# A change to a kernel

A Trainium2 kernel in Tile. Each change is traced through the code before it is run; then its result is given, and at the end why.

## The inputs

From the reference program:

~~~python
D_MODEL = 2048
BATCH = 1
SEQ = 256
DEPTH = 2
N_MEM = 256
NUM_MIXERS = 2
N_A = (DEPTH + 1) // 2
N_B = DEPTH // 2
MIX_WIDTH = (3 * D_MODEL) // 4
XA_HEADS = 4
XA_WIDTH = D_MODEL - MIX_WIDTH
XA_DIM = XA_WIDTH // XA_HEADS
HGRN_HEAD_DIM = 128
HGRN_HEADS = MIX_WIDTH // HGRN_HEAD_DIM
GLA_HEADS = 4
GLA_KEY_WIDTH = MIX_WIDTH // 2
GLA_DK = GLA_KEY_WIDTH // GLA_HEADS
GLA_DV = MIX_WIDTH // GLA_HEADS
GLA_GATE_RANK = 16
GLA_GATE_NORMALIZER = 16.0
CHUNK = 64
D_FF = ((8 * D_MODEL // 3 + 255) // 256) * 256
EPS = 1e-6
HGRN_IN = 4 * MIX_WIDTH + XA_WIDTH
GLA_IN = 2 * GLA_KEY_WIDTH + 2 * MIX_WIDTH + GLA_GATE_RANK + XA_WIDTH
kernel_name = "hgrn2_gla_interleaved_memxattn_trunk"
_drawn_inputs = setup_inputs
def setup_inputs(seed: int = 0) -> dict:
    key = jax.random.key(seed)
    ks = jax.random.split(key, 20)
    f32 = jnp.float32
    def nrm(k, shape, scale):
        return jax.random.normal(k, shape, f32) * scale
    def gain(k, shape):
        return 1.0 + 0.02 * jax.random.normal(k, shape, f32)
    return {
        "x": jax.random.normal(ks[0], (BATCH, SEQ, D_MODEL), f32),
        "mem": jax.random.normal(ks[1], (BATCH, N_MEM, D_MODEL), f32),
        "norm_mix": gain(ks[2], (DEPTH, D_MODEL)),
        "norm_ffn": gain(ks[3], (DEPTH, D_MODEL)),
        "norm_mem": gain(ks[4], (D_MODEL,)),
        "norm_final": gain(ks[5], (D_MODEL,)),
        "hgrn_w_in": nrm(ks[6], (N_A, D_MODEL, HGRN_IN), D_MODEL ** -0.5),
        "hgrn_lb_logits": nrm(ks[7], (N_A, MIX_WIDTH), 0.5),
        "hgrn_onorm": gain(ks[8], (N_A, HGRN_HEAD_DIM)),
        "gla_w_in": nrm(ks[9], (N_B, D_MODEL, GLA_IN), D_MODEL ** -0.5),
        "gla_w_gk": nrm(ks[10], (N_B, GLA_GATE_RANK, GLA_KEY_WIDTH), GLA_GATE_RANK ** -0.5),
        "gla_b_gk": nrm(ks[11], (N_B, GLA_KEY_WIDTH), 0.01),
        "gla_onorm": gain(ks[12], (N_B, GLA_DV)),
        "w_mem_kv": nrm(ks[13], (DEPTH, D_MODEL, 2 * XA_WIDTH), D_MODEL ** -0.5),
        "w_out": nrm(ks[14], (DEPTH, D_MODEL, D_MODEL), D_MODEL ** -0.5),
        "w_gate_up": nrm(ks[15], (DEPTH, D_MODEL, 2 * D_FF), D_MODEL ** -0.5),
        "w_down": nrm(ks[16], (DEPTH, D_FF, D_MODEL), D_FF ** -0.5),
    }
def setup_inputs(seed=0):
    import zlib
    import numpy as np
    out = dict(_drawn_inputs(seed))
    spreads = {}
    factors = {'norm_ffn': 2.727,
     'norm_mem': 8.0,
     'norm_final': 7.528,
     'hgrn_onorm': 4.132,
     'gla_b_gk': 25.355,
     'gla_onorm': 40.937}
    for name, (base, spread) in spreads.items():
        noise = np.random.default_rng([zlib.crc32(name.encode()), seed]).standard_normal(out[name].shape)
        drawn = base * np.exp(spread * noise) if base else spread * noise
        out[name] = __import__('jax').numpy.asarray(drawn.astype(out[name].dtype))
    for name, factor in factors.items():
        out[name] = (out[name] * factor).astype(out[name].dtype)
    return out
~~~

## The kernel

This version passes the check below. Parts that the changes do not touch are left out, as marked.

~~~python
from contextlib import ExitStack
import numpy as np
import concourse.bass as bass
import concourse.tile as tile
from concourse import mybir
from concourse._compat import with_exitstack
F32 = mybir.dt.float32
F32R = mybir.dt.float32r
BF16 = mybir.dt.bfloat16
U8 = mybir.dt.uint8
AF = mybir.ActivationFunctionType
ALU = mybir.AluOpType
AX = mybir.AxisListType
P = 128
T = 256
NT = T // P
D = 2048
KT = D // P
NQ = KT // 4
MIX = 1536
XA = 512
XH = 4
DFF = 5632
GR = 16
DK = 192
DV = 384
EPS = 1e-6
LEVELS = (1, 2, 4, 8, 16, 32, 64)
@with_exitstack
def trunk_kernel(ctx: ExitStack, tc: tile.TileContext, x, mem, norm_mix, norm_ffn, norm_mem,
# ... lines 31 to 33 left out
    const = ctx.enter_context(tc.tile_pool(name="const", bufs=1))
    wts = ctx.enter_context(tc.tile_pool(name="wts", bufs=1))
    away = ctx.enter_context(tc.tile_pool(name="away", bufs=1, space=bass.MemoryType.DRAM))
    opp = ctx.enter_context(tc.tile_pool(name="opp", bufs=8))
    work = ctx.enter_context(tc.tile_pool(name="work", bufs=1))
    small = ctx.enter_context(tc.tile_pool(name="small", bufs=4))
    psum = ctx.enter_context(tc.tile_pool(name="psum", bufs=8, space=bass.MemoryType.PSUM))
    def bank(name):
        return psum.tile([P, 512], F32, tag="bank", name=name)
    mm_ps = aux_ps = bank
    ident = const.tile([P, P], F32, name="ident")
# ... lines 45 to 47 left out
    for q, tg in enumerate(("F", "K", "Q", "sc")):
        mtok.append(work.tile([P, NT, 512], F32, tag=tg, name=f"mtok{q}"))
    def load_mem(q):
        nc.sync.dma_start(out=mtok[q], in_=mem_v[:, :, q * 512:(q + 1) * 512])
    load_mem(0)
    mrow = work.tile([P, P], F32, tag="T", name="mrow")
    nc.gpsimd.memset(mrow, 0.0)
    nc.sync.dma_start(out=mrow[0:KT, :], in_=norm_mem.rearrange("(k p) -> k p", p=P))
    prow = work.tile([P, P], F32, tag="scx", name="prow")
    nc.gpsimd.memset(prow, 0.0)
    h = const.tile([P, NT, D], F32, name="h")
    mask = const.tile([P, len(LEVELS) + 1, 64], U8, name="mask")
    mhalf = const.tile([P, 32], F32, name="mhalf")
    nc.vector.memset(mhalf, -0.5)
    gm = const.tile([P, KT], F32, name="gm")
# ... lines 63 to 65 left out
    pv = const.tile([P, P], F32, name="pv")
# ... lines 67 to 72 left out
    lbt = const.tile([P, 4, 12], F32, name="lbt")
    lb = lbt[:, 2, :]
    oml = lbt[:, 3, :]
    def load_x(i):
        x_v = x[0].rearrange("(t p) d -> p t d", p=P)
        nc.sync.dma_start(out=h[:, :, i * 512:(i + 1) * 512], in_=x_v[:, :, i * 512:(i + 1) * 512])
    def load_params():
# ... lines 80 to 86 left out
        for r0, src in rows:
            nc.sync.dma_start(out=prow[r0:r0 + src.shape[0], :], in_=src)
        bgk = gla_b_gk[0].rearrange("(h c) -> h c", c=DK)
        nc.sync.dma_start(out=prow[77:81, :], in_=bgk[:, 0:P])
        nc.sync.dma_start(out=prow[81:85, 0:DK - P], in_=bgk[:, P:DK])
        maskf = work.tile([P, len(LEVELS) + 1, 64], F32, tag="Q", name="maskf")
        nc.sync.dma_start(out=maskf, in_=c_mask)
# ... lines 94 to 106 left out
        def __init__(self, engine):
            self.engine = engine
        def __getattr__(self, name):
            func = getattr(self.engine, name)
            def issue(*args, **kwargs):
                ins = func(*args, **kwargs)
                if Engine.kept:
                    tc.keep_in_program_order(ins)
                return ins
            return issue
    pe, ve, ac = Engine(nc.tensor), Engine(nc.vector), Engine(nc.scalar)
    waiting = []
    def due(key, work):
        waiting.append((key, len(waiting), work))
        waiting.sort(key=lambda w: w[0])
    def mark(key):
        while waiting and waiting[0][0] <= key:
            waiting.pop(0)[2]()
    def rstd(ss, n, dim, name):
        v = small.tile([P, 8], F32, tag="rv", name=f"{name}_v")
        r = small.tile([P, 8], F32, tag="rr", name=f"{name}_r")
        ve.tensor_scalar(out=v[:, 0:n], in0=ss, scalar1=1.0 / dim, scalar2=EPS, op0=ALU.mult, op1=ALU.add)
        nc.gpsimd.tensor_tensor(out=r[:, 0:n], in0=v[:, 0:n], in1=mhalf[:, 0:n], op=ALU.pow)
        return r
    def square_sum(src, acc, name):
        junk = work.tile([P, 512], BF16, tag="junk", name=f"junk_{name}")
        ac.activation(out=junk[:, 0:src.shape[1]], in_=src, func=AF.Square, accum_out=acc)
    class Quad:
        def __init__(self, tag, name):
            self.h = opp.tile([P, 4, T], F32R, tag=tag, name=f"{name}h")
            self.l = opp.tile([P, 4, T], F32R, tag=tag, name=f"{name}l")
        def x(self, k, t):
            return self.h[:, k, t * P:(t + 1) * P], self.l[:, k, t * P:(t + 1) * P]
        def put(self, k, n, ps, gain=None):
            ho = self.h[:, k:k + n, :].rearrange("p k t -> p (k t)")
            lo = self.l[:, k:k + n, :].rearrange("p k t -> p (k t)")
            if gain is None:
                ac.activation(out=ho, in_=ps, func=AF.Copy)
                ve.tensor_tensor(out=lo, in0=ps, in1=ho.bitcast(F32), op=ALU.subtract)
            else:
                ac.activation(out=ho, in_=ps, func=AF.Copy, scale=gain)
                ve.scalar_tensor_tensor(out=lo, in0=ps, scalar=gain, in1=ho.bitcast(F32),
                                               op0=ALU.mult, op1=ALU.subtract)
    def transposes(srcs, name):
        ps = aux_ps(name)
        turns(ps, [src(t) for src in srcs for t in range(NT)])
        return ps
    def turns(ps, srcs):
        for i, src in enumerate(srcs):
            pe.matmul(ps[:, i * P:(i + 1) * P], src, ident, start=i == 0, stop=i == len(srcs) - 1,
                             is_transpose=True, skip_group_check=True)
    def make_quad(quad, src, gains, same=False):
        for j in range(2):
            ps = transposes([lambda t, k=2 * j + i: src(k, t) for i in range(2)], f"tp_{quad.h.name}{j}")
            if gains is None or same:
                quad.put(2 * j, 2, ps, gains(0) if gains else None)
            else:
                for i in range(2):
                    quad.put(2 * j + i, 1, ps[:, i * T:(i + 1) * T], gains(2 * j + i))
        return quad
    pending = []
    def later(*pieces):
        pending.extend(pieces)
    def step():
        if pending:
            piece = pending.pop(0)
            if piece:
                piece()
    def flush():
        while pending:
            step()
    n_w = [0]
    def side(shape, name):
        return wts.tile(shape, F32, tag="parts", name=name, bufs=6)
    def new_raw():
        i = n_w[0]
        n_w[0] += 1
        return i, wts.tile([P, 4, 512], F32, tag="raw", name=f"raw{i}", bufs=3)
    def split(src, name, by=2):
        n, m = src.shape[1:]
        if n == 1:
            both = wts.tile([P, 2, 1, 512], F32R, tag="part", name=f"parts{name}", bufs=2)
        else:
            both = wts.tile([P, 2, 2, 512], F32R, tag="parts", name=f"parts{name}", bufs=6)
        for k in range(0, n, by):
            j = min(k + by, n)
            ac.copy(out=both[:, 0, k:j, 0:m], in_=src[:, k:j, :])
            ve.tensor_tensor(out=both[:, 1, k:j, 0:m], in0=src[:, k:j, :],
                                    in1=both[:, 0, k:j, 0:m].bitcast(F32), op=ALU.subtract)
        return [(both[:, 0, k, 0:m], both[:, 1, k, 0:m]) for k in range(n)]
    def weights(w, k0, nk, c0, n):
        i, raw = new_raw()
        m = 1 if i == 0 else nk
        for j in range(0, nk, m):
            nc.sync.dma_start(out=raw[:, j:j + m, 0:n],
                              in_=w[(k0 + j) * P:(k0 + j + m) * P, c0:c0 + n].rearrange("(k p) c -> p k c", p=P))
        return [p for k in range(0, nk, 2) for p in split(raw[:, k:k + 2, 0:n], f"{i}_{k}", 1 if i == 0 else 2)]
    def project(quads, order, w, c0, n, name, parts=None, prep=None, by_tile=None, onto=None, key=None):
        parts = parts or [(0, n)]
        ps = [[mm_ps(f"{name}_{i}_{t}") for t in range(NT)] for i in range(len(parts))]
        if by_tile is None:
            groups = [([qi], range(NT)) for qi in range(len(order))]
        else:
            groups = [(range(len(order)), [t]) for t in range(NT)]
        got = {}
        for qis, ts in groups:
            for qi in qis:
# ... lines 214 to 216 left out
                if qi not in got:
                    got[qi] = weights(w, 4 * q, 4, c0, n)
                    if key is not None:
                        mark(key + qi)
                    if onto and qi == 0:
                        for t in range(NT):
                            ac.copy(out=ps[0][t], in_=onto(t))
                for k, (hi, lo) in enumerate(got[qi]):
                    if key is None and (k == 2 or (k == 0 and qi > 0)):
                        step()
                    first = qi == 0 and k == 0 and not onto
                    last = qi == len(order) - 1 and k == 3
                    for t in ts:
                        xh, xl = quads[q].x(k, t)
                        for i, (o, m) in enumerate(parts):
                            acc = ps[i][t][:, 0:m]
                            free = dict(skip_group_check=True) if onto else {}
                            pe.matmul(acc, xh, hi[:, o:o + m], start=first, stop=False, **free)
                            pe.matmul(acc, xh, lo[:, o:o + m], start=False, stop=False, **free)
                            pe.matmul(acc, xl, hi[:, o:o + m], start=False, stop=last, **free)
            if by_tile is not None:
                by_tile(ts[0], ps[0][ts[0]])
        return ps if len(parts) > 1 else ps[0]
    PAIRS = "SSOSSOSB"
    HOMES = (("hq", "hq"),) * 4 + (("F", "K"), ("T", "sc"), ("Q", None), ("v", "gate"))
    FACTORS = {"S": ("x10", "x00", "x01", "x11", "s", "d0", "u", "z"), "O": ("x10", "x00", "x01", "x11", "d0", "d1"),
               "B": ("x10", "x00", "x01", "x11", "s", "d0", "u", "z", "d1")}
    class Forms:
        def __init__(self, p, name):
# ... lines 246 to 249 left out
            if tl is None:
                both = work.tile([P, 2, n, P], F32R, tag=th, name=f"{name}hl")
                self.h, self.l = both[:, 0], both[:, 1]
            else:
                pool = opp if th == "hq" else work
                self.h = pool.tile([P, n, P], F32R, tag=th, name=f"{name}h")
                self.l = pool.tile([P, n, P], F32R, tag=tl, name=f"{name}l")
            self.name = name
        def get(self, name):
            i = self.names.index(name)
            return self.h[:, i, :], self.l[:, i, :]
        def put(self, ps, gains):
            g = work.tile([P, 8, P], F32, tag="stg", name=f"{self.name}g", bufs=2)
            for k in range(2):
                ac.activation(out=g[:, 2 * k:2 * k + 2, :], in_=ps[:, 2 * k * P:(2 * k + 2) * P].rearrange(
                    "p (a t) -> p a t", t=P), func=AF.Copy, scale=gains[k])
            tt = ve.tensor_tensor
            def parts(i, j, n):
                ac.copy(out=self.h[:, i:i + n, :], in_=g[:, j:j + n, :])
                tt(out=self.l[:, i:i + n, :], in0=g[:, j:j + n, :], in1=self.h[:, i:i + n, :].bitcast(F32), op=ALU.subtract)
# ... lines 270 to 282 left out
    TIMES = {"S": (1,) * 7, "O": (0, 2, 2, 2, 2, 0, 0), "H": (0, 2, 2, 2, 1, 0, 1)}
    def load_pair(raw, w, p, c0, c1, n):
        for j, c in ((slice(0, 4, 3), c0), (slice(1, 3), c1)):
            nc.sync.dma_start(out=raw[:, j, 0:n],
                              in_=w[2 * p * P:(2 * p + 2) * P, c:c + n].rearrange("(k p) c -> p k c", p=P))
    def seven(i, raw, between=None):
        n = raw.shape[2]
        tt = ve.tensor_tensor
# ... lines 291 to 300 left out
    class Pair:
        MORE = ("s", "d0", "u", "z")
        def __init__(self, name, more):
            self.main = opp.tile([P, 2, 4, P], F32R, tag="hq", name=f"{name}x")
            self.more = opp.tile([P, 2, 4, P], F32R, tag="tq", name=f"{name}m") if more else None
            self.name = name
        def x(self, k, t):
            return self.main[:, 0, 2 * k + t, :], self.main[:, 1, 2 * k + t, :]
        def get(self, name):
            if name in self.MORE:
                i = self.MORE.index(name)
                return self.more[:, 0, i, :], self.more[:, 1, i, :]
            return self.x(int(name[2]), int(name[1]))
        def put(self, ps, gains):
            v = ps.rearrange("p (a t) -> p a t", t=P)
            if self.more is None:
                for k in range(2):
                    a = slice(2 * k, 2 * k + 2)
                    ac.activation(out=self.main[:, 0, a, :], in_=v[:, a, :], func=AF.Copy, scale=gains[k])
                    ve.scalar_tensor_tensor(out=self.main[:, 1, a, :], in0=v[:, a, :], scalar=gains[k],
                                                   in1=self.main[:, 0, a, :].bitcast(F32), op0=ALU.mult, op1=ALU.subtract)
                return
            g = work.tile([P, 8, P], F32, tag="stg", name=f"{self.name}g", bufs=2)
            for k in range(2):
                a = slice(2 * k, 2 * k + 2)
                ac.activation(out=g[:, a, :], in_=v[:, a, :], func=AF.Copy, scale=gains[k])
            tt = ve.tensor_tensor
            ve.scalar_tensor_tensor(out=g[:, 4, :], in0=g[:, 1, :], scalar=-1.0, in1=g[:, 3, :],
# ... lines 329 to 335 left out
    class Pairs:
        def __init__(self, a, b):
            self.pairs = a, b
        def x(self, k, t):
            return self.pairs[k // 2].x(k % 2, t)
    def project_two(pairs, plan, w, c0, c1, n, name, give, view=lambda ps: ps):
        ps, out = {}, []
        sevens, plains = iter(range(len(PAIRS))), iter(range(plan.count("S"), len(PAIRS)))
        left = {b: plan.count("S") * (b < 8) + 2 * plan.count("-") * (b in (2, 3, 4, 8)) for b in range(1, 9)}
        def product(b, left_factor, right):
            first = b not in ps
            if first:
                ps[b] = bank(f"{name}p{b}")
            left[b] -= 1
            (xh, xl), (hi, lo) = left_factor, right
            acc = ps[b][:, 0:n]
            pe.matmul(acc, xh, hi, start=first, stop=False)
            pe.matmul(acc, xh, lo, start=False, stop=False)
            pe.matmul(acc, xl, hi, start=False, stop=left[b] == 0)
        def add(to, b, other):
            ve.tensor_tensor(out=to, in0=view(ps[b][:, 0:n]), in1=other, op=ALU.add)
        def early():
            l, r = give()
            out.extend((l(0), l(1), r(0), r(1)))
            s0, s1, e1, e0 = out
            ac.copy(out=s0, in_=view(ps[1][:, 0:n]))
            add(e1, 6, s0)
            add(s1, 7, e1)
            add(e0, 5, s1)
            add(e1, 5, e1)
        for at, kind in enumerate(plan):
            i, raw = new_raw()
            if kind == "S":
                p = next(sevens)
                load_pair(raw, w, p, c0, c1, n)
                todo = seven(i, raw[:, :, 0:n])
                last = at == plan.rindex("S")
                for b in (1, 6, 7, 5, 2, 4, 3) if last else (3, 2, 1, 5, 7, 6, 4):
                    product(b, pairs[p].get(todo[b][0]), todo[b][1])
                if last and at == len(plan) - 1:
                    early()
                elif len(pending) > MANY:
                    step()
                continue
            p = next(plains)
            load_pair(raw, w, p, c0, c1, n)
            b00, b01 = split(raw[:, 0:2, 0:n], f"{i}a")
            b11, b10 = split(raw[:, 2:4, 0:n], f"{i}b")
            if at > 0 and at == plan.rindex("S") + 1:
                early()
            for k, (lf, rt) in enumerate(((b00, b01), (b10, b11))):
                step()
                for b, t, right_factor in ((2, 0, lf), (4, 1, lf), (8, 1, rt), (3, 0, rt)):
                    if b == 8 and len(pending) > MANY:
                        step()
                    product(b, pairs[p].x(k, t), right_factor)
        for to, b in zip(out, (2, 4, 3, 8)):
            add(to, b, to)
    def project_halves(forms, kinds, w, c0, c1, name, key, keep):
        left = {b: sum(TIMES[kind][b - 1] for kind in kinds) for b in range(1, 8)}
        ps = {}
        def product(b, left_factor, right):
            first = b not in ps
            if first:
                ps[b] = bank(f"{name}p{b}")
            left[b] -= 1
            (xh, xl), (hi, lo) = left_factor, right
            pe.matmul(ps[b], xh, hi, start=first, stop=False)
            pe.matmul(ps[b], xh, lo, start=False, stop=False)
            pe.matmul(ps[b], xl, hi, start=False, stop=left[b] == 0)
        for p, kind in enumerate(kinds):
# ... lines 407 to 411 left out
            if kind == "S":
                todo = seven(i, raw, lambda: mark(key + p))
                for b in (1, 2, 6, 7, 5, 4, 3) if last else (1, 3, 2, 5, 7, 6, 4):
                    product(b, x(todo[b][0]), todo[b][1])
            else:
                b00, b01 = split(raw[:, 0:2, :], f"{i}a")
                mark(key + p)
                b11, b10 = split(raw[:, 2:4, :], f"{i}b")
                todo = [[(2, "x00", b00), (5, "x10", b01), (4, "x10", b00), (3, "d0", b01)]]
                if kind == "O":
                    todo.append([(2, "x01", b10), (5, "x11", b11), (4, "x11", b10), (3, "d1", b11)])
                else:
                    ve.tensor_tensor(out=raw[:, 3, :], in0=raw[:, 3, :], in1=raw[:, 2, :], op=ALU.subtract)
                    e1, = split(raw[:, 3:4, :], f"{i}c")
                    todo.append([(2, "x01", b10), (3, "x01", b11), (7, "x11", b11), (4, "x11", e1)])
                todo = [m for ms in zip(*todo) for m in ms] if last else todo[0] + todo[1]
                for b, f, right in todo:
                    product(b, x(f), right)
            step()
        return ps
    SEVEN = 3
    MANY = 12
    def h_quad(hq, q, gain, ss, name, queue=later, sevens=SEVEN):
        for t in range(NT):
            square_sum(h[:, t, q * 512:(q + 1) * 512], ss[:, t, q:q + 1], f"{name}{q}{t}")
        def turn():
            both = []
            for p in (2 * q, 2 * q + 1):
                both.append(Pair(f"{name}{p}", p < sevens))
                ps = transposes([lambda t, c=(2 * p + k) * P: h[:, t, c:c + P] for k in range(2)], f"tp_{name}{p}")
                both[-1].put(ps, [gain[:, 2 * p + k:2 * p + k + 1] for k in range(2)])
            hq[q] = Pairs(*both)
            hq.setdefault("pairs", {}).update({2 * q: both[0], 2 * q + 1: both[1]})
        queue(turn)
    def h_forms(forms, n, gain, ss, name):
        for t in range(NT):
            square_sum(h[:, t, n * 512:(n + 1) * 512], ss[:, t, n:n + 1], f"{name}{n}{t}")
        def turn(p):
            forms[p] = Forms(p, f"{name}{p}")
            ps = aux_ps(f"tp_{name}{p}")
            turns(ps, [h[:, t, (2 * p + k) * P:(2 * p + k + 1) * P] for t, k in ((1, 0), (0, 0), (0, 1), (1, 1))])
            forms[p].put(ps, [gain[:, 2 * p + k:2 * p + k + 1] for k in range(2)])
        later(lambda: turn(2 * n), lambda: turn(2 * n + 1))
    def h_scale(ss, name):
        red = small.tile([P, NT], F32, tag="hred", name=f"{name}_red")
        ve.reduce_sum(out=red, in_=ss, axis=AX.X)
        return rstd(red, NT, D, name)
    def new_ss(name):
        return small.tile([P, NT, NQ], F32, tag="hss", name=name)
    def add_h(ps, c0, n):
        for t in range(NT):
            hs = h[:, t, c0:c0 + n]
            ve.tensor_tensor(out=hs, in0=ps[t][:, 0:n], in1=hs, op=ALU.add)
    memq = []
    def prep_mem(q):
        if q > 0:
            load_mem(q)
        memq.append(make_quad(Quad("tq", f"mem{q}"), lambda k, t: mtok[q][:, t, k * P:(k + 1) * P],
                              lambda k: g_mem[:, 4 * q + k:4 * q + k + 1]))
    def mem_scale():
        mss = small.tile([P, NT, 4], F32, tag="mss", name="mss", bufs=1)
        for q in range(NQ):
            for t in range(NT):
                square_sum(mtok[q][:, t, :], mss[:, t, q:q + 1], f"m{q}{t}")
        mred = small.tile([P, NT], F32, tag="mred", name="mred", bufs=1)
        ve.reduce_sum(out=mred, in_=mss, axis=AX.X)
        return rstd(mred, NT, D, "rm")
    kT, vm = [], []
    for l in range(2):
        kv = side([P, 2, XH * T], f"kv{l}")
        kT.append(kv[:, 0, :].rearrange("p (h t) -> p h t", t=T))
        vm.append(kv[:, 1, :].rearrange("p (m c) -> p m c", c=XA))
        ps = project(memq, range(NQ), w_mem_kv[l], 0, XA, f"mk{l}", prep=prep_mem if l == 0 else None)
        if l == 0:
            rm = mem_scale()
        ks = work.tile([P, NT, XA], F32, tag="stg", name=f"ks{l}", bufs=2)
        for t in range(NT):
            ac.activation(out=ks[:, t, :], in_=ps[t], func=AF.Copy, scale=rm[:, t:t + 1])
        def turn_keys(l=l, ks=ks):
            for j in range(2):
                tp = transposes([lambda t, c=2 * j + i: ks[:, t, c * P:(c + 1) * P] for i in range(2)], f"tk{l}{j}")
                ve.tensor_copy(kT[l][:, 2 * j:2 * j + 2, :].rearrange("p h t -> p (h t)"), tp)
        later(turn_keys)
        ps = project(memq, range(NQ), w_mem_kv[l], XA, XA, f"mv{l}", prep=load_x if l == 0 else None)
        if l == 0:
            load_params()
            hq, ss, first_turns = {}, new_ss("ss_x"), []
            for q in range(NQ):
                h_quad(hq, q, g_mix[0], ss, "hx", later if q > 1 else first_turns.append)
        for t in range(NT):
            ac.activation(out=vm[l][:, t, :], in_=ps[t], func=AF.Copy, scale=rm[:, t:t + 1])
    kv_out = away.tile([P, 2, XH * T], F32, name="kv_out")
    later(lambda: nc.scalar.dma_start(out=kv_out, in_=kv))
    def attention(l, ps, r, yq):
        xs = work.tile([P, NT, XA], F32, tag="stg", name=f"xs{l}", bufs=2)
        for t in range(NT):
            for c0, src in ps[t]:
                ac.activation(out=xs[:, t, c0:c0 + src.shape[1]], in_=src, func=AF.Copy, scale=r[:, t:t + 1])
        scale = float(P) ** -0.5
        st = {}
        def turn_queries():
            st["xT"] = xT = work.tile([P, XH, T], F32, tag="Q", name=f"xT{l}")
            for j in range(2):
                tp = transposes([lambda t, c=2 * j + i: xs[:, t, c * P:(c + 1) * P] for i in range(2)], f"tx{l}{j}")
                ve.tensor_copy(xT[:, 2 * j:2 * j + 2, :].rearrange("p h t -> p (h t)"), tp)
        def softmax(t):
            xT = st["xT"]
            prob = st["prob", t] = work.tile([P, XH, T], F32, tag="FK"[t], name=f"prob{l}{t}")
            mx, nb, sm, rs = [small.tile([P, XH], F32, tag=tg, name=f"{tg}{l}{t}") for tg in ("mx", "nb", "sm", "rs")]
            for j in range(2):
# ... lines 522 to 527 left out
                ve.tensor_scalar(out=nb[:, 2 * j:2 * j + 2], in0=mx[:, 2 * j:2 * j + 2],
                                        scalar1=-scale, scalar2=None, op0=ALU.mult)
                for i in range(2):
                    c = 2 * j + i
# ... lines 532 to 534 left out
            for c in range(XH):
                ve.tensor_scalar(out=prob[:, c, :], in0=prob[:, c, :],
                                        scalar1=rs[:, c:c + 1], scalar2=None, op0=ALU.mult)
        def turn_probs(m):
            pT = st["pT", m] = work.tile([P, XH, T], F32, tag=("T", "sc")[m], name=f"pT{l}{m}")
            for j in range(2):
                tp = transposes([lambda t, c=2 * j + i: st["prob", t][:, c, m * P:(m + 1) * P] for i in range(2)],
                                f"ap{l}{m}{j}")
                ve.tensor_copy(pT[:, 2 * j:2 * j + 2, :].rearrange("p h t -> p (h t)"), tp)
        def mix():
            quad = yq[3] = Quad("tq", f"y{l}_3")
            for j in range(2):
                op = aux_ps(f"ao{l}{j}")
                for i in range(2):
                    c = 2 * j + i
                    for m in range(2):
                        pe.matmul(op[:, i * T:(i + 1) * T], vm[l][:, m, c * P:(c + 1) * P],
                                         st["pT", m][:, c, :], start=m == 0, stop=m == 1)
                quad.put(2 * j, 2, op)
        later(turn_queries, None, lambda: softmax(0), lambda: softmax(1), None,
              lambda: turn_probs(0), lambda: turn_probs(1), mix)
    def decays(st, F, name):
        n = F.shape[1]
        tots = work.tile([P, n * T], F32, tag="T", name=f"T{name}")
        st["T"] = {1: F.rearrange("p n t -> p (n t)")}
        at = 0
        for m in LEVELS[:-1]:
            tv = st["T"][m].rearrange("p (b o) -> p b o", o=2)
            nb = n * T // (2 * m)
            st["T"][2 * m] = tots[:, at:at + nb]
            ve.tensor_tensor(out=st["T"][2 * m], in0=tv[:, :, 0], in1=tv[:, :, 1], op=ALU.mult)
            at += nb
    def put_queries(st, Q, n0, n, ps, scale):
        v = ps.rearrange("p (n c o) -> p n c o", n=n, o=2)
        qv = Q[:, 0, n0:n0 + n, :].rearrange("p n (c o) -> p n c o", o=2)
        t2 = st["T"][2].rearrange("p (n c) -> p n c", c=T // 2)[:, n0:n0 + n, :]
        ac.activation(out=qv[:, :, :, 0], in_=v[:, :, :, 0], func=AF.Copy, scale=scale)
        for i in range(n):
            ac.activation(out=Q[:, 1, n0 + i, :].rearrange("p (b o m) -> p b o m", o=2, m=2)[:, :, 1, :],
                                 in_=v[:, i, :, 1].rearrange("p (b m) -> p b m", m=2), func=AF.Copy, scale=scale)
        ve.scalar_tensor_tensor(out=qv[:, :, :, 1], in0=v[:, :, :, 1], scalar=scale, in1=t2,
                                       op0=ALU.mult, op1=ALU.mult)
    def gated_scores(st, heads, name):
        nh = len(heads)
        ng = NT * nh
        def place(at, cols, i, ps, m):
            rows, n = ps.shape[0], at.shape[1]
            nb = 64 // m
            ve.copy_predicated(
                out=at[0:rows].rearrange("p g (b o m) -> p g b o m", o=2, m=m)[:, :, :, cols, :],
                mask=mask[0:rows, i, :].rearrange("p (b m) -> p b m", m=m).unsqueeze(1).broadcast_to([rows, n, nb, m]),
                data=ps.rearrange("p g (b m) -> p g b m", m=m))
        def grow(m):
            Q, K = st["Q"], st["K"]
            nb = K.shape[1] * T // (2 * m)
            tv = st["T"][m].rearrange("p (b o) -> p b o", o=2)
            qv = Q[:, 0, :, :].rearrange("p n (b o m) -> p (n b) o m", o=2, m=m)[:, :, 1 if m > 1 else 0, :]
            kv = K.rearrange("p n (b o m) -> p (n b) o m", o=2, m=m)[:, :, 0, :]
            ve.tensor_tensor(out=qv, in0=qv, in1=tv[:, :, 0].unsqueeze(2).broadcast_to([P, nb, m]), op=ALU.mult)
            ve.tensor_tensor(out=kv, in0=kv, in1=tv[:, :, 1].unsqueeze(2).broadcast_to([P, nb, m]), op=ALU.mult)
        def score(ps, f, t, q, i, parts, n=P):
            pe.matmul(ps[0:n], st["K"][:, f, t * P:t * P + n], q, start=i == 0, stop=i == len(parts) - 1)
        def even_diagonal():
            sc = st["sc"] = work.tile([P, ng, P], F32, tag="sc", name=f"sc{name}")
            nc.gpsimd.memset(sc, 0.0)
            ps = aux_ps(f"sd{name}").rearrange("p (g c) -> p g c", c=64)
            for t in range(NT):
                for a, parts in enumerate(heads):
                    for i, f in enumerate(parts):
                        q = st["Q"][:, 0, f, t * P:(t + 1) * P].rearrange("p (c o) -> p c o", o=2)[:, :, 0]
                        score(ps[:, t * nh + a, :], f, t, q, i, parts)
            place(sc, 0, 0, ps[:, 0:ng, :], 1)
            grow(1)
        def pairs():
            sc = st["sc"]
            for t in range(NT):
                ps = aux_ps(f"sp{name}{t}").rearrange("p (g x c) -> p g x c", x=2, c=64)
                for a, parts in enumerate(heads):
                    for i, f in enumerate(parts):
                        q = st["Q"][:, :, f, t * P:(t + 1) * P].rearrange("p x (b o m) -> p x b o m", o=2, m=2)[:, :, :, 1, :]
                        score(ps[:, a, :, :].rearrange("p x (b m) -> p x b m", m=2), f, t, q, i, parts)
                place(sc[:, t * nh:(t + 1) * nh, :], 1, 1, ps[:, 0:nh, 1, :], 1)
                place(sc[:, t * nh:(t + 1) * nh, :], 1, 2, ps[:, 0:nh, 0, :], 2)
            grow(2)
        def level(li):
            m = LEVELS[li]
            keys = max(P - m, 96)
            ps = aux_ps(f"sl{name}{m}").rearrange("p (g c) -> p g c", c=64)
            for t in range(NT):
                for a, parts in enumerate(heads):
                    for i, f in enumerate(parts):
                        q = st["Q"][:, 0, f, t * P:(t + 1) * P].rearrange("p (b o m) -> p b o m", o=2, m=m)[:, :, 1, :]
                        score(ps[:, t * nh + a, :].rearrange("p (b m) -> p b m", m=m), f, t, q, i, parts, keys)
            place(st["sc"], 1, 1 + li, ps[0:keys, 0:ng, :], m)
            grow(m)
        def across():
            scx = st["scx"] = work.tile([P, nh, P], F32, tag="scx", name=f"scx{name}")
            px = aux_ps(f"px{name}")
            for a, parts in enumerate(heads):
                for i, f in enumerate(parts):
                    score(px[:, a * P:(a + 1) * P], f, 0, st["Q"][:, 0, f, P:T], i, parts)
            ac.copy(out=scx.rearrange("p a t -> p (a t)"), in_=px[:, 0:nh * P])
        return [even_diagonal, None, pairs, None, lambda: level(2), lambda: level(3), None, lambda: level(4),
                lambda: level(5), None, lambda: level(6), across]
    def readout(st, a, nh, t, v, ops):
        sc, scx = st["sc"], st["scx"]
        if t == 0:
            pe.matmul(ops, sc[:, a, :], v(0), start=True, stop=True)
        else:
            pe.matmul(ops, scx[:, a, :], v(0), start=True, stop=False)
            pe.matmul(ops, sc[:, nh + a, :], v(1), start=False, stop=True)
    def hgrn_group(w, g, hq, r, yq):
        st = {}
        def stages(plan, *what):
            dst = []
            def give():
                for c0, name, func in what:
                    tag, bufs = ("stg", 2) if name in "fq" else (name, 1)
                    dst.append(work.tile([P, NT, 512], F32, tag=tag, name=f"{name}s{g}", bufs=bufs))
                return [lambda t, d=d: d[:, t, :] for d in dst]
            (ca, na, fa), (cb, nb, fb) = what
            project_two(hq["pairs"], plan, w, ca + 512 * g, cb + 512 * g, 512, f"h{na}{g}", give)
            for d, (c0, name, func) in zip(dst, what):
                for t in range(NT):
                    ac.activation(out=d[:, t, :], in_=d[:, t, :], func=func, scale=r[:, t:t + 1])
            return dst
        def turn_f():
            F = work.tile([P, 4, T], F32, tag="F", name=f"F{g}")
            K = st["K"] = work.tile([P, 4, T], F32, tag="K", name=f"K{g}")
            for j in range(2):
                tp = transposes([lambda t, c=2 * j + i: fs[:, t, c * P:(c + 1) * P] for i in range(2)], f"tf{g}{j}")
                for i in range(2):
                    c = 2 * j + i
                    ve.tensor_scalar(out=F[:, c, :], in0=tp[:, i * T:(i + 1) * T],
                                            scalar1=oml[:, 4 * g + c:4 * g + c + 1],
                                            scalar2=lb[:, 4 * g + c:4 * g + c + 1], op0=ALU.mult, op1=ALU.add)
            ve.tensor_scalar(out=K, in0=F, scalar1=-1.0, scalar2=1.0, op0=ALU.mult, op1=ALU.add)
            decays(st, F, f"h{g}")
        def turn_q():
            Q = st["Q"] = work.tile([P, 2, 4, T], F32, tag="Q", name=f"Q{g}")
            for j in range(2):
                tp = transposes([lambda t, c=2 * j + i: qs[:, t, c * P:(c + 1) * P] for i in range(2)], f"tq{g}{j}")
                put_queries(st, Q, 2 * j, 2, tp, 1.0)
        def read():
            for t in range(NT):
                po = aux_ps(f"po{g}{t}")
                for a in range(4):
                    readout(st, a, 4, t, lambda s: v[:, s, a * P:(a + 1) * P], po[:, a * P:(a + 1) * P])
                ss = small.tile([P, 4], F32, tag="oss", name=f"oss{g}{t}")
                for a in range(4):
                    square_sum(po[:, a * P:(a + 1) * P], ss[:, a:a + 1], f"o{g}{t}{a}")
                ro = rstd(ss, 4, P, f"ro{g}{t}")
                for a in range(4):
                    c = slice(a * P, (a + 1) * P)
                    ve.scalar_tensor_tensor(out=gate[:, t, c], in0=po[:, c], scalar=ro[:, a:a + 1],
                                                   in1=gate[:, t, c], op0=ALU.mult, op1=ALU.mult)
        def turn_y():
            yq[g] = make_quad(Quad("tq", f"y0_{g}"), lambda k, t: gate[:, t, k * P:(k + 1) * P], lambda k: g_ho, same=True)
        fs, qs = stages("----SSS-", (MIX, "f", AF.Sigmoid), (0, "q", AF.Silu))
        later(None, None, turn_f, turn_q, None, *gated_scores(st, [[0], [1], [2], [3]], f"h{g}"))
        v, gate = stages("----SSS-" if g < 2 else "----SS--", (2 * MIX, "v", AF.Copy), (3 * MIX, "gate", AF.Silu))
        later(None, None, read, None, turn_y)
    def hgrn(hq, r, yq):
        w = hgrn_w_in[0]
        later(*first_turns)
        ps = project(hq, (2, 3, 0, 1), w, 4 * MIX, XA, "hx")
        attention(0, [[(0, ps[t])] for t in range(NT)], r, yq)
        for g in range(3):
            hgrn_group(w, g, hq, r, yq)
    def gla_pair(w, pr, dec, decay, hq, r, yq):
        kw = MIX // 2
        st = {}
        def turn_k():
            decays(st, dec[pr], f"g{pr}")
            K = st["K"] = work.tile([P, 4, T], F32, tag="K", name=f"GK{pr}")
            for j in range(2):
                tp = transposes([lambda t, i=i: ks[:, t, j, i * P:(i + 1) * P] for i in range(2)], f"tgk{pr}{j}")
                ac.copy(out=K[:, 2 * j:2 * j + 2, :].rearrange("p h t -> p (h t)"), in_=tp)
        def turn_q():
            Q = st["Q"] = work.tile([P, 2, 4, T], F32, tag="Q", name=f"GQ{pr}")
            for j in range(2):
                tp = transposes([lambda t, i=i: qs[:, t, j, i * P:(i + 1) * P] for i in range(2)], f"tgq{pr}{j}")
                put_queries(st, Q, 2 * j, 2, tp, float(DK) ** -0.5)
        def read(a):
            hd = 2 * pr + a
            for t in range(NT):
                po = aux_ps(f"gpo{hd}{t}")
                readout(st, a, 2, t, lambda s: v[a][:, s, :], po[:, 0:DV])
                ss = small.tile([P, 4], F32, tag="oss", name=f"goss{hd}{t}")
                square_sum(po[:, 0:DV], ss[:, 0:1], f"go{hd}{t}")
                ro = rstd(ss[:, 0:1], 1, DV, f"gro{hd}{t}")
                ve.scalar_tensor_tensor(out=gate[a][:, t, :], in0=po[:, 0:DV], scalar=ro[:, 0:1],
                                               in1=gate[a][:, t, :], op0=ALU.mult, op1=ALU.mult)
        def turn_y(a):
            hd = 2 * pr + a
            for i in range(3):
                f = 3 * hd + i
                q, k = divmod(f, 4)
                if k == 0:
                    yq[q] = Quad("tq", f"y1_{q}")
                tp = transposes([lambda t: gate[a][:, t, i * P:(i + 1) * P]], f"ty1_{f}")
                yq[q].put(k, 1, tp[:, 0:T], g_go[:, i:i + 1])
        dst = []
        def give():
            for name in "kq":
                dst.append(work.tile([P, NT, 2, T], F32, tag="stg", name=f"gs{name}{pr}", bufs=2))
                nc.gpsimd.memset(dst[-1][:, :, :, DK:T], 0.0)
            return [lambda t, d=d: d[:, t, :, 0:DK] for d in dst]
        project_two(hq["pairs"], "-----SS-", w, kw + pr * 2 * DK, pr * 2 * DK, 2 * DK, f"gk{pr}", give,
                    lambda ps: ps.rearrange("p (a c) -> p a c", c=DK))
        for d in dst:
            for t in range(NT):
                ac.activation(out=d[:, t, :, 0:DK], in_=d[:, t, :, 0:DK], func=AF.Copy, scale=r[:, t:t + 1])
        ks, qs = dst
        scores = gated_scores(st, [[0, 1], [2, 3]], f"g{pr}")
        if pr == 0:
            scores[5:5] = [lambda: decay(1), None]
        later(None, None, turn_k, turn_q, None, *scores)
        gate, v = [], []
        for a in range(2):
            def give():
                for dst, tag in ((gate, "gate"), (v, "v")):
                    dst.append(work.tile([P, NT, DV], F32, tag=tag, name=f"g{tag}{pr}{a}"))
                return [lambda t, d=d[a]: d[:, t, :] for d in (gate, v)]
            project_two(hq["pairs"], "------S-" if a == 0 else "-----SS-", w, 2 * kw + MIX + (2 * pr + a) * DV, 2 * kw + (2 * pr + a) * DV, DV,
                        f"gg{pr}{a}", give)
            for dst, func in ((gate[a], AF.Silu), (v[a], AF.Copy)):
                for t in range(NT):
                    ac.activation(out=dst[:, t, :], in_=dst[:, t, :], func=func, scale=r[:, t:t + 1])
            later(None, None, lambda a=a: read(a), None, lambda a=a: turn_y(a))
    def gla(hq, r, yq):
        w = gla_w_in[0]
        half = (GR + XA) // 2
        kv = side([P, 2, XH * T], "kv")
        nc.scalar.dma_start(out=kv, in_=kv_out)
        kT[1] = kv[:, 0, :].rearrange("p (h t) -> p h t", t=T)
        vm[1] = kv[:, 1, :].rearrange("p (m c) -> p m c", c=XA)
        gk = side([P, 6, T], "gk")
        wgk = gk[:, 0:4, :]
        nc.gpsimd.memset(wgk, 0.0)
        nc.sync.dma_start(out=wgk[0:GR, :, 0:DK], in_=gla_w_gk[0].rearrange("r (h c) -> r h c", c=DK))
        psx = [project(hq, range(NQ), w, 3 * MIX + i * half, half, f"gx{i}") for i in range(2)]
        low = gk[:, 4, :].rearrange("p (t c) -> p t c", c=P)
        nc.gpsimd.memset(low, 0.0)
        for t in range(NT):
            ac.activation(out=low[:, t, 0:GR], in_=psx[0][t][:, 0:GR], func=AF.Copy, scale=r[:, t:t + 1])
        lowT = gk[:, 5, :]
        dec = {}
        def turn_low():
            tp = transposes([lambda t: low[:, t, :]], "tlow")
            ve.tensor_copy(lowT, tp[:, 0:T])
        def decay(pr):
            F = dec[pr] = work.tile([P, 4, T], F32, tag="F", name=f"GF{pr}")
            ab = work.tile([P, 4, T], F32, tag="stg", name=f"ab{pr}", bufs=2)
            for a in range(2):
                hd = 2 * pr + a
                zp = aux_ps(f"zp{hd}")
                for j in range(2):
                    pe.matmul(zp[:, j * T:(j + 1) * T], wgk[:, hd, j * P:(j + 1) * P], lowT,
                                     start=True, stop=True)
                for j in range(2):
                    zs = zp[:, j * T:(j + 1) * T]
                    bz = b_gk[j][:, hd:hd + 1]
                    ac.activation(out=ab[:, 2 * a + j, :], in_=zs, func=AF.Abs, bias=bz)
                    ve.tensor_scalar(out=F[:, 2 * a + j, :], in0=zs, scalar1=bz, scalar2=0.0,
                                            op0=ALU.add, op1=ALU.min)
            abf = ab.rearrange("p n t -> p (n t)")
            Ff = F.rearrange("p n t -> p (n t)")
            ac.activation(out=abf, in_=abf, func=AF.Exp, scale=-1.0)
            ac.activation(out=abf, in_=abf, func=AF.Ln, bias=1.0)
            ve.tensor_tensor(out=Ff, in0=Ff, in1=abf, op=ALU.subtract)
            ac.activation(out=Ff, in_=Ff, func=AF.Exp, scale=1.0 / 16.0)
        attention(1, [[(0, psx[0][t][:, GR:half]), (half - GR, psx[1][t][:, 0:half])] for t in range(NT)], r, yq)
        later(turn_low, lambda: decay(0))
        for pr in range(2):
            gla_pair(w, pr, dec, decay, hq, r, yq)
    PARTS = ((0,), (1, 2), (3, 4), (5, 6), (7, 8), (9, 10))
    KINDS = ("SHOSHOSO", "HHOSSOSO", "SHOSSOSO", "SSOSSOHS", "SSOSSOSS")
    WHEN = (dict(sums=101, gate=101, turn=((102, 103), (104, 105)), back=(13, 101)),
            dict(sums=10, gate=12, turn=((12, 100), (12, 100)), back=(100, 101)),
            dict(sums=10, gate=12, turn=((12, 101), (12, 101)), back=(100, 101)),
            dict(sums=10, gate=11, turn=((13, 101), (13, 101)), back=(13, 101)))
    def ffn(l, forms, r, after, tail=None):
        sq = {}
        def up_block(b):
            ps = project_halves(forms, KINDS[min(b, 4)], w_gate_up[l], 512 * b, DFF + 512 * b, f"f{l}_{b}_",
                                100 * b, 0 if b else 3)
            when = WHEN[min(b, 3)]
            got = {}
            def sums():
                got["e"] = e = work.tile([P, NT, 512], F32, tag="stg", name=f"e{l}_{b}", bufs=2)
                got["s"] = s = work.tile([P, NT, 512], F32, tag="stg", name=f"s{l}_{b}", bufs=2)
                e0, e1, s0, s1 = e[:, 0, :], e[:, 1, :], s[:, 0, :], s[:, 1, :]
                ac.copy(out=e0, in_=ps[1])
                for out, p, q in ((s0, 2, e0), (e1, 6, e0), (s1, 7, e1), (e1, 5, e1), (e0, 5, s1),
                                  (s1, 4, s1), (e1, 3, e1)):
                    ve.tensor_tensor(out=out, in0=ps[p], in1=q, op=ALU.add)
            def gate():
                e, s = got["e"], got["s"]
                for t in range(NT):
                    ac.activation(out=s[:, t, :], in_=s[:, t, :], func=AF.Silu, scale=r[:, t:t + 1])
                for t in range(NT):
                    ve.scalar_tensor_tensor(out=s[:, t, :], in0=e[:, 1 - t, :], scalar=r[:, t:t + 1], in1=s[:, t, :],
                                            op0=ALU.mult, op1=ALU.mult)
            def turn(j):
                if j == 0:
                    sq[b] = Quad("tq", f"s{l}_{b}")
                got[j] = transposes([lambda t, c=(2 * j + i) * P: got["s"][:, t, c:c + P] for i in range(2)],
                                    f"tp_{sq[b].h.name}{j}")
            due(100 * b + when["sums"], sums)
            due(100 * b + when["gate"], gate)
            for j, (k0, k1) in enumerate(when["turn"]):
                due(100 * b + k0, lambda j=j: turn(j))
                due(100 * b + k1, lambda j=j: sq[b].put(2 * j, 2, got[j]))
        def down(i, n, key, back):
            if i == len(PARTS) - 1:
                if n == NQ - 1 and tail:
                    flush()
                    project(sq, PARTS[i], w_down[l], 512 * n, 512, f"fd{l}_{i}_{n}", by_tile=tail)
                    return
                ps = project(sq, PARTS[i], w_down[l], 512 * n, 512, f"fd{l}_{i}_{n}")
                add_h(ps, 512 * n, 512)
                after(n)
                return
            hs = h[:, :, 512 * n:512 * n + 512]
            ps = project(sq, PARTS[i], w_down[l], 512 * n, 512, f"fd{l}_{i}_{n}", onto=lambda t: hs[:, t, :], key=key)
            def give_back():
                for t in range(NT):
                    ac.copy(out=hs[:, t, :], in_=ps[t])
            due(back, give_back)
        todo = []
        for b in range(DFF // 512):
            up_block(b)
            todo += [(i, n) for i, part in enumerate(PARTS) if part[-1] == b - 1 for n in range(NQ)]
            for j in range(2):
# ... lines 870 to 873 left out
        for n in range(NQ):
            down(len(PARTS) - 1, n, None, None)
    flush()
    r = h_scale(ss, "rx")
    for l in range(2):
        yq = {}
        (hgrn if l == 0 else gla)(hq, r, yq)
        hq2, ss2 = {}, new_ss(f"ss_f{l}")
        for n in range(NQ):
# ... lines 883 to 887 left out
        if l == 0:
            hq = {}
            ffn(0, hq2, r2, lambda n: h_quad(hq, n, g_mix[1], ss, "hm1_", sevens=2))
            r = h_scale(ss, "rm1")
        else:
            gf = []
            def close(n, t):
                hs = h[:, t, n * 512:(n + 1) * 512]
                square_sum(hs, ss[:, t, n:n + 1], f"fin{n}{t}")
                if n < NQ - 1:
                    ve.tensor_tensor(out=hs, in0=hs, in1=gf[-1][:, n % 2 * 512:(n % 2 + 1) * 512], op=ALU.mult)
            def last(n):
                if n % 2 == 0:
                    gf.append(work.tile([P, 1024], F32, tag="stg", name=f"gf{n}", bufs=2))
                    nc.scalar.dma_start(out=gf[-1], in_=norm_final[n * 512:n * 512 + 1024].partition_broadcast(P))
                for t in range(NT):
                    close(n, t)
            out_v = out[0].rearrange("(t p) d -> p t d", p=P)
            def tail(t, ps):
# ... lines 907 to 909 left out
                red = small.tile([P, NT], F32, tag="hred", name=f"fin_red{t}")
                ve.reduce_sum(out=red[:, 0:1], in_=ss[:, t, :], axis=AX.X)
                r = rstd(red[:, 0:1], 1, D, f"rfin{t}")
                for c0, c1 in ((0, 512), (1024, 1536), (512, 1024), (1536, D)):
                    hs = h[:, t, c0:c1]
                    if c0 == 1024:
                        ac.activation(out=hs, in_=hs, func=AF.Copy, scale=r[:, 0:1])
                    elif c1 < D:
                        ve.tensor_scalar(out=hs, in0=hs, scalar1=r[:, 0:1], scalar2=None, op0=ALU.mult)
                    else:
                        ve.scalar_tensor_tensor(out=hs, in0=hs, scalar=r[:, 0:1], in1=gf[-1][:, 512:1024],
                                                       op0=ALU.mult, op1=ALU.mult)
                    (nc.scalar if c0 >= 1024 else nc.sync).dma_start(out=out_v[:, t, c0:c1], in_=hs)
            ffn(1, hq2, r2, last, tail)
_INS = ['x', 'mem', 'norm_mix', 'norm_ffn', 'norm_mem', 'norm_final', 'hgrn_w_in', 'hgrn_lb_logits',
        'hgrn_onorm', 'gla_w_in', 'gla_w_gk', 'gla_b_gk', 'gla_onorm', 'w_mem_kv', 'w_out',
        'w_gate_up', 'w_down']
_OUTS = [((1, T, D), 'float32')]
def _constants():
    ident = np.eye(P, dtype=np.float32)
    mask = np.zeros((P, len(LEVELS) + 1, 64), np.float32)
    for c in range(64):
        mask[2 * c, 0, c] = 1
        mask[2 * c:2 * c + 2, 1, c] = 1
        for i, m in enumerate(LEVELS[1:]):
            b = c // m
            mask[2 * b * m:(2 * b + 1) * m, 2 + i, c] = 1
    return {'ident': ident, 'mask': mask}
def kernel(**inputs):
# ... lines 939 to 943 left out
    for name, a in {**given, **_constants()}.items():
        arrays[f"in_{name}_dram"] = a
        args.append(nc.dram_tensor(f"in_{name}_dram", a.shape, mybir.dt.from_np(a.dtype), kind="ExternalInput").ap())
    for i, (shape, dtype) in enumerate(_OUTS):
        dt = mybir.dt.from_np(np.dtype(dtype))
        args.append(nc.dram_tensor(f"out_{i}_dram", shape, dt, kind="ExternalOutput").ap())
# ... lines 950 to 954 left out
~~~

## The check

Each version is built for the chip and then run in the instruction-level simulator with its race detector on. The run must end, and the outputs must be finite and agree with the reference within bounds. A version can fail by a data race, a semaphore race, a deadlock, NaN or inf, wrong values, a read of memory that it has not written, or a refusal by the build. The simulator fills memory that was never written with NaN and refuses most reads of bytes that still belong to an earlier tile. Tile gives a tile its slot at its first write; tiles of one tag take their slots in the order in which the code first writes them, while other ready work may be reordered; a deadlock over slots is found when the kernel is built.

## Change 1, to the kernel above

~~~diff
--- before.py
+++ after.py
@@ -693,7 +693,7 @@
         fs, qs = stages("----SSS-", (MIX, "f", AF.Sigmoid), (0, "q", AF.Silu))
         later(None, None, turn_f, turn_q, None, *gated_scores(st, [[0], [1], [2], [3]], f"h{g}"))
         v, gate = stages("----SSS-" if g < 2 else "----SS--", (2 * MIX, "v", AF.Copy), (3 * MIX, "gate", AF.Silu))
-        later(None, None, read, None, turn_y)
+        later(*([None, None, read, None, turn_y] if g < 2 else [read, None, turn_y]))
     def hgrn(hq, r, yq):
         w = hgrn_w_in[0]
         later(*first_turns)
@@ -740,7 +740,7 @@
                 dst.append(work.tile([P, NT, 2, T], F32, tag="stg", name=f"gs{name}{pr}", bufs=2))
                 nc.gpsimd.memset(dst[-1][:, :, :, DK:T], 0.0)
             return [lambda t, d=d: d[:, t, :, 0:DK] for d in dst]
-        project_two(hq["pairs"], "-----SS-", w, kw + pr * 2 * DK, pr * 2 * DK, 2 * DK, f"gk{pr}", give,
+        project_two(hq["pairs"], "------S-", w, kw + pr * 2 * DK, pr * 2 * DK, 2 * DK, f"gk{pr}", give,
                     lambda ps: ps.rearrange("p (a c) -> p a c", c=DK))
         for d in dst:
             for t in range(NT):
@@ -756,7 +756,7 @@
                 for dst, tag in ((gate, "gate"), (v, "v")):
                     dst.append(work.tile([P, NT, DV], F32, tag=tag, name=f"g{tag}{pr}{a}"))
                 return [lambda t, d=d[a]: d[:, t, :] for d in (gate, v)]
-            project_two(hq["pairs"], "------S-" if a == 0 else "-----SS-", w, 2 * kw + MIX + (2 * pr + a) * DV, 2 * kw + (2 * pr + a) * DV, DV,
+            project_two(hq["pairs"], "-----SS-" if a == 0 else "-----SS-", w, 2 * kw + MIX + (2 * pr + a) * DV, 2 * kw + (2 * pr + a) * DV, DV,
                         f"gg{pr}{a}", give)
             for dst, func in ((gate[a], AF.Silu), (v[a], AF.Copy)):
                 for t in range(NT):
~~~

### Trace

1. Hunks, in order.
 - `hgrn_group`: for g=2, the queue gets `[read, None, turn_y]`, two `None` pieces fewer. It concerns the bank tag and the tags gate, v and tq.
 - `gla_pair`, gk: the plan goes from "-----SS-" to "------S-". It concerns pairs[0..1], banks 1..8 and tags stg, raw, parts.
 - `gla_pair`, gg with a=0: "------S-" becomes "-----SS-". The same resources are concerned, plus gate and v.

2. Does every S find its factors? `next(sevens)` yields 0, then 1. Layer 1 is built with `sevens=2`, so `Pair(..., p < sevens)` gives `more` to pairs 0 and 1. Two S's reach exactly those. `plains` starts at `plan.count("S")`: pairs 2..7 for two S's, 1..7 for one. Each plan has eight characters, so each pair is taken once.

3. Do start and stop flags match? With one S, left[1]=1, left[2]=1+14=15 and left[8]=14. With two, left[1]=2, left[2]=14 and left[8]=12. A plain issues 2, 4, 8 and 3 twice each, an S issues 1..7 once, and every count ends at 0. `stop=left[b] == 0` falls on the last product, and early() at position 7 reads only 1, 6, 7 and 5, finished at position 6.

4. Can a piece ask for a bank while eight are held? Plains hold 2, 4, 8, 3; an S adds 1, 5, 7, 6. A piece runs after an S only if `len(pending) > MANY` (12).
 - Before gk0: the psx projections make up to 14 steps, then attention adds 8 pieces and `turn_low`, decay(0) make 10. Six plains take 12 steps, leaving 0 at the S.
 - gg pr0 a=0 starts at 5+14=19. Position 0 takes 4 (15), position 1 takes 3 (12), positions 2 to 4 take 6 (6). Both S's see 6 and take no step. Position 7 leaves 4, and five more make 9.

5. gg pr0 a=1 rewrites the single-slot tags gate and v in `give`, at position 7 before its steps. Is turn_y(0) traced by then? It is the ninth piece, and five plains give ten steps. It closes with one step to spare; formerly there were 7 pieces.

6. Pair 1. gk1 begins with 5 pieces and its 12 steps before the S empty them, so head 1's gate is consumed. Then 17 are queued. In gg a=0: 13, 11, 9, 7, 5 after positions 0 to 4, no step at the S's, 3 at the end, 8 with the new five. gg a=1 has ten steps before early(), so gate and v are again free.

7. stg has two slots. xs is read by turn_queries and ab0 by decay(0), both traced before gk0's `give`. ks and qs are read by turn_k and turn_q (pieces 3 and 4) before decay(1) (piece 11) writes ab1. F's last reader for pair 0 is grow(1) in even_diagonal, piece 6, also ahead.

8. The parts tag has six slots, with kv and gk occupying two in gla. Is gk live at the added S? decay(1) is piece 11, traced at position 1 of gg a=0; the S's are at 5 and 6. gk0 loses an S while gk is live. The inside of `seven` is left out, but no S moves to a place with more side tiles live.

9. tq has eight slots: two `more` tiles and quads 3, 0, 1 make eight, and yq[2] starts in turn_y of head 2 (f=8). Formerly six pieces put it at position 2 of the last gg; now eight put it at position 3. Both precede S positions 5 and 6, where `more` is last read, so slot demand relative to those reads is unchanged. By this count ten tiles are wanted at that moment in either version; the printed lines do not fully explain how this is satisfied. This stays the residual doubt.

10. hgrn, g=2. The 17 pieces fall to 3 after "----SS--"; three more make 6, formerly 8. FIFO keeps `across` before `read`, and v and gate were scaled by the activations before `later`. Nothing reads a `None`. turn_y now comes earlier for the w_out projection, whose call is left out, and the lines of `project` before `weights` are too. All layer-0 `more` reads precede it, so yq[2] has slots.

11. Values: both plan kinds compute the same 2x2 block product, and each pair of heads keeps five S's in all. No tile shape grows, so space is unchanged.

12. Forecast: a pass. The riskiest access is the rewrite of gate and v in gg pr0 a=1, closed by the `step()` in each plain, ten against nine pieces. The tq doubt would appear as a deadlock, but the change does not tighten it.

Verdict before the run: it passes the check (chance of passing: 83 in 100).

### Result

The version passed the check. It also gave the right result on a Trainium2 chip.

## Why change 1 passed

A near version deadlocked:

~~~text
DeadlockException: Deadlock detected!
Tile scg1_11534 (needed by I-11535, InstMemset from kernel.py::599) is waiting for a slot of tag 'sc' of pool 'work' (bufs=1); all of that tag's slots are held by scg0_10397.
Tile tlow_10169 (needed by I-10170, InstMatmult from kernel.py::112) is waiting for a slot of tag 'bank' of pool 'psum' (bufs=8); all of that tag's slots are held by gk0p1_10141, gk0p2_9900, gk0p3_9912, gk0p4_9904, gk0p5_10145, gk0p6_10153, gk0p7_10149, gk0p8_9908.
[cut]
~~~

From that version to this one:

~~~diff
--- before.py
+++ after.py
@@ -693,6 +693,6 @@
         fs, qs = stages("----SSS-", (MIX, "f", AF.Sigmoid), (0, "q", AF.Silu))
         later(None, None, turn_f, turn_q, None, *gated_scores(st, [[0], [1], [2], [3]], f"h{g}"))
-        v, gate = stages("----SSS-" if g < 2 else "-----SS-", (2 * MIX, "v", AF.Copy), (3 * MIX, "gate", AF.Silu))
-        later(None, None, read, None, turn_y)
+        v, gate = stages("----SSS-" if g < 2 else "----SS--", (2 * MIX, "v", AF.Copy), (3 * MIX, "gate", AF.Silu))
+        later(*([None, None, read, None, turn_y] if g < 2 else [read, None, turn_y]))
     def hgrn(hq, r, yq):
         w = hgrn_w_in[0]
@@ -741,5 +741,5 @@
                 nc.gpsimd.memset(dst[-1][:, :, :, DK:T], 0.0)
             return [lambda t, d=d: d[:, t, :, 0:DK] for d in dst]
-        project_two(hq["pairs"], "----S-S-", w, kw + pr * 2 * DK, pr * 2 * DK, 2 * DK, f"gk{pr}", give,
+        project_two(hq["pairs"], "------S-", w, kw + pr * 2 * DK, pr * 2 * DK, 2 * DK, f"gk{pr}", give,
                     lambda ps: ps.rearrange("p (a c) -> p a c", c=DK))
         for d in dst:
@@ -757,5 +757,5 @@
                     dst.append(work.tile([P, NT, DV], F32, tag=tag, name=f"g{tag}{pr}{a}"))
                 return [lambda t, d=d[a]: d[:, t, :] for d in (gate, v)]
-            project_two(hq["pairs"], "-----SS-" if a == 0 else "----SS--", w, 2 * kw + MIX + (2 * pr + a) * DV, 2 * kw + (2 * pr + a) * DV, DV,
+            project_two(hq["pairs"], "-----SS-" if a == 0 else "-----SS-", w, 2 * kw + MIX + (2 * pr + a) * DV, 2 * kw + (2 * pr + a) * DV, DV,
                         f"gg{pr}{a}", give)
             for dst, func in ((gate[a], AF.Silu), (v[a], AF.Copy)):
~~~

The riskiest point is `step()` tracing a bank-taking piece while `project_two` holds all eight banks. Plains open 2, 4, 8 and 3. An S adds 1, 5, 7 and 6, which are only drained in `early()`. For a plain, that runs under `at == plan.rindex("S") + 1`, before its steps.

In the near version gk0 used "----S-S-". Attention's 8 pieces, `turn_low` and `decay(0)` make ten, if nothing older is queued. The plains at positions 0 to 3 take eight, and the S at 4 opens the last four banks. The plain at 5 is not after the last S, so it steps without `early()`, and the next piece is `turn_low`. The message agrees: `tlow_10169` waits for a bank, and `gk0p1` to `gk0p8` hold all eight. Its wait on tag `sc` is likely a consequence.

With "------S-", six plains offer twelve steps for the ten pieces while only four banks are held. The S takes no step, since the queue is not above `MANY`, and position 7 calls `early()` first. In the gg plans the S's are adjacent, and the queue is at most 6 there, so no step falls between them.

The rule comes from the code and the message: no bank-taking piece on which the reads in `early()` depend, by data or by slot order, may be traced between the opening of all eight banks and `early()`.

The trace in hindsight. The forecast was right. Step 4 decided it: it asked the bank question and counted 0 pieces at gk0's S and 6 at the S's of gg pr0 a=0; both recount. It did not say that separated S's would be fatal.

Step 8 is false: "traced at position 1 of gg a=0". Positions 0 to 3 take 4, 3, 2 and 2 pieces, so piece 11, `decay(1)`, falls at position 3. That is still before the S's.

Step 9's ten tq tiles against eight slots recount. The pass settles that no deadlock follows, but not why; the closing was partly a guess. Steps 8 and 10 also leaned on left-out lines of `seven` and the w_out call. Step 5's ten steps against nine pieces recount and keep `gate` and `v` safe.

To carry over. When a plan string of `project_two` changes, count the pending pieces at each position and check that no bank-taking piece on which the reads in `early()` depend, by data or by slot order, is stepped after an S has opened all eight banks and before `early()` drains them.
